# A change to a kernel

A Trainium2 kernel in raw Bass. Each change is traced through the code before it is run; then its result is given, and at the end why.

## The inputs

From the reference program:

~~~python
D_MODEL = 1024
BATCH = 1
SEQ = 512
DEPTH = 2
GRID_W = 64
CTX_LEN = 256
HEAD_DIM = 64
N_Q_HEADS = 8
N_KV_HEADS = 2
GQA_GROUP = N_Q_HEADS // N_KV_HEADS
ATTN_WIDTH = N_Q_HEADS * HEAD_DIM
KV_WIDTH = N_KV_HEADS * HEAD_DIM
CONV_GROUPS = 4
CONV_WIDTH = CONV_GROUPS * 64
CONV_K = 3
FOURIER_GROUPS = 4
FOURIER_GROUP_DIM = 64
FOURIER_WIDTH = FOURIER_GROUPS * FOURIER_GROUP_DIM
N_BRANCHES = 3
D_FF = 4 * D_MODEL
Q_BLOCK = 128
ROPE_THETA = 10000.0
ROPE_HALF = HEAD_DIM // 2
EPS = 1e-6
N_MOD = 6
OFF_B = 0
OFF_C = OFF_B + CONV_WIDTH
OFF_X = OFF_C + CONV_WIDTH
OFF_F = OFF_X + CONV_WIDTH
OFF_Q = OFF_F + FOURIER_WIDTH
OFF_K = OFF_Q + ATTN_WIDTH
OFF_V = OFF_K + KV_WIDTH
OFF_G = OFF_V + KV_WIDTH
IN_WIDTH = OFF_G + N_BRANCHES * D_MODEL
N_EVEN = (DEPTH + 1) // 2
N_ODD = DEPTH // 2
CONF_WIDTH = D_MODEL // 2
CONF_KERNEL = 31
LRU_WIDTH = D_MODEL // 2
LRU_HEADS = 8
LRU_HEAD_DIM = LRU_WIDTH // LRU_HEADS
LRU_CONV = 4
LRU_C = 8.0
AB_OUT = CONF_WIDTH + LRU_WIDTH
def setup_inputs(seed=0):
    out = dict(first_inputs(seed))
    for name, value in second_inputs(seed + 1).items():
        if name != "x":
            out[name + "_2"] = value
    return out
def setup_inputs(seed=0):
    import zlib
    import numpy as np
    out = dict(_drawn_inputs(seed))
    spreads = {}
    factors = {'ctx': 2.874,
     'g_q': 8.0,
     'g_k': 8.0,
     'conf_ln_b_2': 3.896,
     'lru_b_a_2': 22.341,
     'lru_b_x_2': 8.0}
    for name, (base, spread) in spreads.items():
        noise = np.random.default_rng([zlib.crc32(name.encode()), seed]).standard_normal(out[name].shape)
        drawn = base * np.exp(spread * noise) if base else spread * noise
        out[name] = __import__('jax').numpy.asarray(drawn.astype(out[name].dtype))
    for name, factor in factors.items():
        out[name] = (out[name] * factor).astype(out[name].dtype)
    return out
~~~

## The kernel

This version passes the check below. Parts that the changes do not touch are left out, as marked.

~~~python
from contextlib import ExitStack
import numpy as np
import concourse.bass as bass
from concourse import mybir
F32 = mybir.dt.float32
F32R = mybir.dt.float32r
ALU = mybir.AluOpType
ACT = mybir.ActivationFunctionType
AX_X = mybir.AxisListType.X
P = 128
D = 1024
KB = D // P
SEQ = 512
CTX = 256
DEPTH = 2
HEAD = 64
N_HEADS = 8
N_MOD = 6
# ... lines 19 to 21 left out
R = 4
TILE = KB * P
# ... lines 24 to 30 left out
HALF_GROUPS = {(0, "ctx"): (0, 8, 16), (0, "main"): (1, 0, 0), (1, "main"): (1, 0, 0)}
# ... lines 32 to 36 left out
    return max(n for n, (a, b, _) in enumerate(MOD_STEPS) if (a, b) == (i, k))
# ... lines 38 to 41 left out
M_ORDER = (6, 7, 0, 1, 2, 3, 4, 5)
# ... lines 43 to 46 left out
DVE_TAPS = (0,) + tuple(range(17, CONF_WIDTH))
PAD = 16
AB_GATE_TILE = (5, 7, 10, 12)
AB_LRU, AB_GELU, AB_TAPS, AB_TILES = 8, 13, 17, 25
# ... lines 51 to 65 stand in the diff
        ("c", 8), ("c_ctx", 8), ("b_mod0", 48), ("b_mod1", 48),
        ("g1_0", 8), ("g1_1", 8), ("g2_0", 8), ("g2_1", 8),
        ("w_conv0", 6), ("w_conv1", 6), ("gq0", 1), ("gq1", 1), ("gk0", 1), ("gk1", 1),
        ("pre_mix0", 8), ("pre_mix1", 8), ("post_mix0", 8), ("post_mix1", 8),
# ... lines 70 to 73 left out
    ):
        cols[name] = (at, n)
        at += n
    return cols, at
VCOL, N_VCOL = vector_columns()
def plan():
    steps, at = [], 0
    def add(kind, n, layer=0, stream="main"):
# ... lines 82 to 117 left out
def stream_tiles(w):
    out = []
    def cols(m, first, n):
        part = m[:, first:first + n * P].reshape(KB, P, n, P)
# ... lines 122 to 130 left out
    def mix(length):
        half, kts = length // 2, length // 2 // P
        k, rows = np.arange(half), []
        for parity in range(2):
            ang = 2 * np.pi * (np.outer(k, 2 * k + parity) % length) / length
            big = np.stack([np.cos(ang), -np.sin(ang)]) / np.sqrt(length)
            rows.append(big.astype(np.float32).reshape(2 * kts, P, half))
        rows = np.concatenate(rows).transpose(1, 0, 2).reshape(P, -1)
        for i in range(0, rows.shape[1], TILE):
            t = np.zeros((P, TILE), np.float32)
            part = rows[:, i:i + TILE]
# ... lines 142 to 154 stand in the diff
                out.append(np.concatenate(both).reshape(KB, P, P).transpose(1, 0, 2).reshape(P, TILE))
    def lru_gates():
        t = np.zeros((P, 2, 4, P), np.float32)
        for i, name in enumerate(("lru_w_a_2", "lru_w_x_2")):
# ... lines 159 to 161 left out
        return t.reshape(P, TILE)
    def ffn(gate, up, down):
        for first, n in FFN_GROUPS:
# ... lines 165 to 167 left out
            for m in range(KB):
                t = np.zeros((P, TILE), np.float32)
                part = down[first * P:(first + n) * P, m * P:(m + 1) * P]
                t[:, :n * P] = part.reshape(n, P, P).transpose(1, 0, 2).reshape(P, n * P)
                out.append(t)
    for kind, layer, stream, at in plan()[0]:
# ... lines 174 to 190 left out
        elif kind == "merge":
            cols(w["w_in"][layer], 14 * P + 2 * D, 8)
            for m in range(0, KB, 2):
                both = [w["w_attn_out"][layer][:, n * P:(n + 1) * P] for n in (m, m + 1)]
# ... lines 195 to 230 left out
            for h in range(1, 8):
                cols(w["ml_w_in_2"][0], D + h * P, 1)
                cols(w["ml_w_in_2"][0], 2 * D + (h - 1) * P, 1)
            cols(w["ml_w_in_2"][0], 2 * D + 7 * P, 1)
# ... lines 235 to 240 stand in the diff
    def put(name, v):
        at, n = VCOL[name]
        t[:, at:at + n] = np.asarray(v).reshape(n, P).T
    put("c", w["c"])
# ... lines 245 to 286 left out
class Counts:
    def __init__(self):
        self.n, self.i, self.per, self.at = {}, None, {}, {}
    def now(self, sem, more=0):
        n = self.n.get(id(sem), 0) + more
        if self.i is not None and id(sem) in self.per:
            return self.i * self.per[id(sem)] + n
        assert self.i is None or n - more == self.at.get(id(sem), 0), "a count that changes in a loop"
        return n
    def next(self, sem, n=1):
        self.n[id(sem)] = self.n.get(id(sem), 0) + n
        return self.now(sem)
    def enter(self, i, per):
        self.at = dict(self.n)
# ... lines 301 to 307 left out
def build(nc, ws, vecs, mats, ropes, x_in, ctx_in, bv_in, out, upto=None):
    steps, n_tiles = plan()
    if upto is not None:
        n_tiles = steps[upto][3]
        steps = steps[:upto]
    with ExitStack() as stack:
        def sb(name, shape, dt=F32):
            return stack.enter_context(nc.sbuf_tensor(name, shape, dt))
        def sem(name):
            return stack.enter_context(nc.semaphore(name))
        raw = sb("raw", [P, R, TILE])
        w_hi = sb("w_hi", [P, R, TILE], F32R)
        w_lo = sb("w_lo", [P, R, TILE], F32R)
        x = sb("x", [P, KB, SEQ])
        xc = sb("xc", [P, KB, CTX])
        h_hi = sb("h_hi", [P, KB, SEQ], F32R)
        h_lo = sb("h_lo", [P, KB, SEQ], F32R)
        y_hi = sb("y_hi", [P, KB, SEQ], F32R)
        y_lo = sb("y_lo", [P, KB, SEQ], F32R)
        z = sb("z", [P, 16, SEQ])
        kv = sb("kv", [P, 12, SEQ], F32R)
        scr = sb("scr", [P, 4, SEQ])
        vec = sb("vec", [P, N_VCOL])
        mat = sb("mat", [P, 4 * P])
        mod = sb("mod", [P, DEPTH, N_MOD * KB, 2])
        gain = sb("gain", [P, DEPTH, 2, 2, KB])
# ... lines 334 to 341 stand in the diff
        decay = sb("decay", [P, 4])
        unused_root = sb("unused_root", [P, 1])
        unused_exp = sb("unused_exp", [P, 1])
        ones_r = sb("ones_r", [P, P], F32R)
        ident_r = sb("ident_r", [P, P], F32R)
        head_pick = sb("head_pick", [P, P])
        v_bias = sb("v_bias", [P, 8])
        o_bias = sb("o_bias", [P, 8])
        half_b = sb("half_b", [P, 8])
        half_ba = sb("half_ba", [P, 4])
        half_bx = sb("half_bx", [P, 4])
        half_decay = sb("half_decay", [P, 4])
        bank = [stack.enter_context(nc.psum_tensor(f"bank{i}", [P, SEQ], F32)) for i in range(4, 8)]
        ring = stack.enter_context(nc.psum_tensor("ring", [P, R, SEQ], F32))
        ones, ident, head_ones, causal = (mat[:, i * P:(i + 1) * P] for i in range(4))
# ... lines 357 to 393 left out
        lo_ready = sem("lo_ready")
        consts = sem("constants_ready")
# ... lines 396 to 410 left out
        s_silu = sem("conditions_activated")
# ... lines 412 to 420 left out
        s_gate_read = sem("fill_read_by_scalar")
# ... lines 422 to 476 left out
        s_acc = sem("squares_summed")
# ... lines 478 to 482 left out
        s_first_cols = sem("first_mod_columns_ready")
        s_xc_sq = sem("ctx_squares_ready")
        s_first_shift = sem("first_shift_ready")
        s_x_sq = sem("x_squares_ready")
        s_x_added = sem("x_squares_added")
# ... lines 488 to 493 stand in the diff
        s_out = sem("stored")
        block = stack.enter_context(nc.Block())
        def length(stream):
            return SEQ if stream == "main" else CTX
        def x_of(stream):
            return x if stream == "main" else xc
        def first_row(i, half):
            return ring[:, 2 * i + half, :]
# ... lines 502 to 541 left out
        def gate_out(i):
            m, branch = M_ORDER[i // 2], i % 2
            return scr[:, m % 2, :] if branch else z[:, m, :]
        def attn_gate(m):
            return z[:, 12 + m if m < 4 else 4 + m, :]
        class Fill:
            def __init__(self, layer, stream, first, shares):
                self.first, self.T, self.layer, self.of = first, length(stream), layer, HALF_GROUPS[layer, stream][0]
                self.tiles = fill_tiles(layer, stream)
                self.job, self.reader, self.columns = [], [], {}
                n = {"act": 0, "dve": 0}
# ... lines 553 to 580 stand in the diff
                assert len(self.ends) == shares + 1
            def share(self, i):
                return [divmod(s, 8) for s in range(self.ends[i], self.ends[i + 1])]
# ... lines 584 to 590 stand in the diff
            pro, per = shares(stream)
            return Fill(layer, stream, first, pro + per * N_HEADS)
        def branch_read(fl, pair_):
# ... lines 594 to 601 stand in the diff
        def fill_bank(h, i):
            job = 1 + 3 * h + (0 if h == 7 else i)
            return bank[2][:, :] if job % 2 else ring[:, 3, :]
        def turned_bank(h):
# ... lines 606 to 634 left out
        def grouped(eng, n, first, body, C, per=None, size=R):
# ... lines 636 to 651 left out
        def at(ap, block, off):
# ... lines 653 to 656 left out
        def _(sp):
            sp.dma_start(vec[:, :], vecs).then_inc(s_vec, 16)
            for t in range(FIRST):
                if t in FIRST_IN_RING:
                    sp.wait_ge(s_first, FIRST_IN_RING[t] + 1)
                sp.dma_start(first_tile(t), ws[t]).then_inc(s_first_in[t], 16)
                if t == R - 1:
                    sp.dma_start(mat[:, :], mats).then_inc(s_mat, 16)
                if t == 2 * R - 2:
                    sp.dma_start(xc[:, :, :], ctx_in.rearrange("(k p) t -> p k t", p=P)).then_inc(s_ctx, 16)
                    sp.dma_start(bias_rows, bv_in.rearrange("o (h p) -> (o h) p", p=P)).then_inc(s_bv, 16)
            for u, t in enumerate((0, *FIRST_IN_RING)):
# ... lines 669 to 674 stand in the diff
            def loads(a, b):
                with sp.Fori(0, (b - a) // R, 1) as i:
                    for u in range(R):
                        sp.wait_ge(w_ready, i * R + (a + u - R + 1))
                        sp.dma_start(raw[:, u, :], ws[bass.ds(i * R + (a + u), 1)].rearrange("o p n -> (o p) n"))\
                            .then_inc(loaded[u], 16)
            def mod_load(tile):
                if tile >= MOD_BUFFERS:
                    sp.wait_ge(s_mod_read, mod_last(*divmod(tile - MOD_BUFFERS, KB)) + 1)
                sp.dma_start(mod_weights(tile), ws[n_tiles + tile]).then_inc(s_mod_in[tile % MOD_BUFFERS], 16)
# ... lines 685 to 697 left out
            for k in range(KB):
                sp.wait_ge(s_x, 3 * KB + k + 1)
                sp.dma_start(out[k * P:(k + 1) * P, :], x[:, k, :]).then_inc(s_out, 16)
            sp.wait_ge(s_out, 16 * KB)
        @block.scalar
        def _(act):
            C = Counts()
            def split(c, off=0):
# ... lines 706 to 710 left out
                nc.scalar.activation(w_hi[:, t % R, :], raw[:, t % R, :], ACT.Copy).then_inc(w_hi_ready, 1)
            def done(c, off=0):
                act.wait_ge(tile_done, off + (c + 1 + R))
# ... lines 714 to 726 left out
            def upper(n, src, dst, bias=None):
                for k in range(n):
                    act.wait_ge(t_ready, C.next(t_ready))
                    if bias is None:
                        nc.scalar.activation(dst(k), src(k), ACT.Copy).then_inc(hi_ready, 1)
# ... lines 732 to 756 left out
            def ab(first):
# ... lines 758 to 762 left out
                def recurrent_upper(b):
                    act.wait_ge(s_rec, b + 1)
                    nc.scalar.activation(y_hi[:, 4 + b, :], xv[:, b, :], ACT.Copy).then_inc(s_rec_hi, 1)
                def value(n, b):
                    tile(n, z[:, b, :], ACT.Identity, half_b[:, b:b + 1], 0.5)
                def gate(n, b):
                    tile(n, z[:, 4 + b, :], ACT.Tanh, half_b[:, 4 + b:5 + b], 0.5)
                def conv_input_upper(b):
                    act.wait_ge(s_ci, b + 1)
                    nc.scalar.activation(cin_hi[:, b, PAD:], z[:, b, :], ACT.Copy).then_inc(s_ci_hi, 1)
# ... lines 773 to 807 left out
                def lru_upper(b):
                    act.wait_ge(s_lru, b + 1)
                    nc.scalar.activation(y_hi[:, 4 + b, :], xv[:, b, :], ACT.Copy).then_inc(s_lru_hi, 1)
# ... lines 811 to 855 left out
                for b in range(4):
                    act.wait_ge(s_ln, b + 1)
                    nc.scalar.activation(y_hi[:, b, :], z[:, 4 + b, :], ACT.Silu, bias=v("ln_b", b)).then_inc(act_own, 1)
                    C.next(act_own)
                    nc.scalar.activation(z[:, 4 + b, :], z[:, 4 + b, :], ACT.Silu, bias=v("ln_b", b)).then_inc(s_conf_hi, 1)
            def mix_out(layer, first):
                for u in range(KB):
# ... lines 863 to 869 left out
                    nc.scalar.activation(z[:, u, :], ring[:, c % R, :], ACT.Copy).then_inc(evac, 1)
                split(first + KB)
            def residual_parts(i, first, gain):
                begun(first)
                for k in range(KB):
                    act.wait_ge(s_x, C.next(s_x))
                    nc.scalar.activation(h_hi[:, k, :], x[:, k, :], ACT.Copy, scale=v(gain, k)).then_inc(hi_ready, 1)
# ... lines 877 to 879 left out
                for u in range(4):
# ... lines 881 to 883 left out
                    nc.scalar.activation(first_raw(u), ring[:, c % R, :], ACT.Copy).then_inc(post, 1)
                act.wait_ge(ss_ready, C.next(ss_ready))
                column_roots(SEQ)
            def ffn(layer, first):
# ... lines 888 to 891 left out
                nc.scalar.activation(h_rstd, bank[0][:, :], ACT.Copy).then_inc(s_h_rstd, 1)
                split(first + 6)
                for m in range(2):
                    act.wait_ge(s_scaled, scaled_before[i] + m + 1)
                    nc.scalar.activation(scr[:, m, :], scr[:, m, :], ACT.Silu).then_inc(evac, 1)
                for u in range(4, FFN_TILES):
# ... lines 898 to 905 left out
                    nc.scalar.activation(g, g, ACT.Silu).then_inc(evac, 1)
            def query_key_parts(h, first=0, last=4):
# ... lines 908 to 912 left out
                for o, src, scale in parts[first:last]:
                    nc.scalar.activation(o, src, ACT.Copy, scale=scale).then_inc(s_qk_hi, 1)
# ... lines 915 to 930 left out
            def ml_in(first):
# ... lines 932 to 935 left out
                nc.scalar.activation(h_rstd, bank[0][:, :], ACT.Copy).then_inc(s_h_rstd, 1)
                split(first + 5)
                f_rows = slice(32, 40)
                rows = [scr[f_rows, n, :] for n in range(2)]
# ... lines 940 to 956 left out
                nc.scalar.activation(rows[1], rows[1], ACT.Ln, bias=mat[f_rows, 0:1]).then_inc(s_act, 1)
# ... lines 958 to 986 left out
            def step(ins):
                ins.then_inc(act_own, 1)
                act.wait_ge(act_own, C.next(act_own))
            def mlstm(first):
                prod0 = C.now(s_prod)
                def upper_part(n):
# ... lines 993 to 997 left out
                    nc.scalar.activation(kv[:, 8 + 2 * (k % 2), j], scr[:, 2 + k % 2, j], ACT.Copy).then_inc(s_prod_hi, 1)
# ... lines 999 to 1011 left out
                def fill(h, n):
# ... lines 1013 to 1020 left out
                    if t % 2 or h == 7:
                        nc.scalar.activation(z[:, 8 + h, :], fill_bank(h, 1), ACT.Tanh, bias=o_bias[:, h:h + 1],
                                             scale=0.5).then_inc(s_gate_read, 1)
                    else:
                        nc.scalar.activation(z[:, 15, :], fill_bank(h, 0), ACT.Identity, bias=v_bias[:, h + 1:h + 2])\
                            .then_inc(s_gate_read, 1)
# ... lines 1027 to 1064 left out
                for h in range(N_HEADS):
                    act.wait_ge(s_normed, h + 1)
                    nc.scalar.activation(y_hi[:, h, :], head_out(h), ACT.Copy).then_inc(hi_ready, 1)
# ... lines 1068 to 1083 left out
            def first_mod(first):
                def row(i):
                    act.wait_ge(s_first, KB * (2 - i))
                    nc.scalar.activation(first_rows(i)[:, 0, :], first_row(i, 0), ACT.Copy).then_inc(s_first_rows, 1)
                act.wait_ge(s_ctx, 16)
                for k in range(KB):
                    nc.scalar.activation(xc_squares[:, k * CTX:(k + 1) * CTX], xc[:, k, :], ACT.Square).then_inc(s_xc_sq, 1)
# ... lines 1091 to 1102 left out
            def v_tile(stream, c):
# ... lines 1104 to 1106 left out
                nc.scalar.activation(z[:, 13, :T], bank[2][:, :T], ACT.Copy).then_inc(evac, 1)
            def v_upper(stream):
# ... lines 1109 to 1111 left out
                nc.scalar.activation(v_hi[:, kt:kt + T // P, :, 0:HEAD].rearrange("p k g d -> p (k g) d"),
                                     bank[3][:, :T].rearrange("p (k d) -> p k d", d=HEAD),
                                     ACT.Copy).then_inc(hi_ready, 1)
            def head_tile(layer, stream, c, n, ss0):
# ... lines 1116 to 1122 left out
                nc.scalar.activation(z[:, b, :T], ring[:, c % R, :T], ACT.Copy, scale=g).then_inc(evac, 1)
            def head_roots(n, T, ss0, rot0=None):
# ... lines 1125 to 1129 left out
                nc.scalar.activation(scr[:, 0, :w * HEAD].rearrange("p (g d) -> p g d", d=HEAD),
                                     head_rstd(n, w).rearrange("p (g o) -> p g o", o=1).to_broadcast([P, w, HEAD]),
                                     ACT.Copy).then_inc(s_head_rows, 1)
# ... lines 1133 to 1140 left out
            def front(layer, stream, first):
                T, nf = length(stream), mix_tiles(stream)
                def z_tile(c, block):
                    split(c)
                    done(c)
                    nc.scalar.activation(z[:, block, :T], ring[:, c % R, :T], ACT.Copy).then_inc(evac, 1)
# ... lines 1147 to 1156 left out
                for tt in range(T // P):
                    nc.scalar.activation(y_hi[:, 4 + tt, :], bank[tt][:, :], ACT.Copy).then_inc(hi_ready, 1)
# ... lines 1159 to 1183 left out
            def attention(layer, stream, first):
# ... lines 1185 to 1188 left out
                def fill(i):
                    for t, k in fl.share(i):
                        (kind, n), c = fl.tiles[t], first + t
# ... lines 1192 to 1195 left out
                        if kind == "gate":
                            done(c)
                            if n % 2 and n >= 4:
                                act.wait_ge(s_fill_read, read0 + branch_read(fl, n // 4 - 1))
                            if n == 4:
                                act.wait_ge(s_free, C.next(s_free))
# ... lines 1202 to 1211 stand in the diff
                    r, ps = h % 4 * 32, bank[2 + h % 2]
                    nc.scalar.activation(z[s, Z_Q + b, :T], ps[0:HEAD, :T], ACT.Copy).then_inc(s_on, 1)
                    nc.scalar.activation(scr[r:r + 1, 2 + h // 4, :T], ps[HEAD:HEAD + 1, :T], ACT.Copy)\
                        .then_inc(s_on, 1)
                def shift(h):
                    act.wait_ge(s_mrow, C.next(s_mrow))
                    act.wait_ge(s_q, C.next(s_q, 2))
                    nc.scalar.activation(y_lo[SHIFT:SHIFT + 1, 6 + h % 2, :T], bank[2 + h % 2][0:1, :T], ACT.Copy,
# ... lines 1220 to 1283 left out
            def merge(layer, stream, first):
                T = length(stream)
                def gate(m):
# ... lines 1287 to 1298 left out
                for j in range(4):
                    split(first + KB + j)
                    for m in (2 * j, 2 * j + 1):
                        act.wait_ge(t_ready, C.next(t_ready))
                        nc.scalar.activation(h_hi[:, m, :T], z[:, m, :T], ACT.Copy, scale=0.5).then_inc(hi_ready, 1)
# ... lines 1304 to 1321 left out
            def kv_norm1(first):
# ... lines 1323 to 1327 left out
                nc.scalar.activation(ctx_k_square, ring[:, first % R, :CTX], ACT.Square).then_inc(sq_ready, 1)
                nc.scalar.activation(z[:, CTX_K, :CTX], ring[:, first % R, :CTX], ACT.Copy, scale=v("gk1")).then_inc(evac, 1)
                norm(1, "main", first, 0)
                done(first + 1)
                nc.scalar.activation(z[:, 13, :CTX], ring[:, (first + 1) % R, :CTX], ACT.Copy).then_inc(evac, 1)
                split(first + 1)
            def kv_tail():
                head_roots(0, CTX, C.now(ss_ready))
                v_upper("ctx")
                C.next(ss_ready)
            act.sem_inc(w_hi_ready, FIRST)
            act.wait_ge(s_vec, 16)
# ... lines 1340 to 1346 stand in the diff
            for n, (kind, layer, stream, first) in enumerate(steps):
                if kind == "mod":
                    first_mod(first + FIRST)
                elif kind == "x_roots":
# ... lines 1351 to 1386 left out
        def _(pe):
# ... lines 1388 to 1433 left out
            def x_spread():
                pe.wait_ge(s_x_rstd, 1)
                for tt in range(SEQ // P):
                    m = nc.tensor.matmul(bank[3][:, tt * P:(tt + 1) * P], first_main[:, tt:tt + 1].to_broadcast([P, P]),
                                         ident, start=True, stop=True)
                m.then_inc(s_x_spread, 1)
            def column_sums(T, is_summed, at_block, done=ss_ready):
                for k in range(1 if is_summed else KB):
                    if is_summed:
                        pe.wait_ge(s_acc, C.next(s_acc))
# ... lines 1444 to 1449 left out
                    m.then_inc(done, 1)
            def spread_rstd(T, spread):
                pe.wait_ge(s_rstd, C.next(s_rstd))
                for tt in range(T // P):
                    m = nc.tensor.matmul(spread[:, tt * P:(tt + 1) * P], rstd_cols[:, tt:tt + 1].to_broadcast([P, P]),
                                         ident, start=True, stop=True)
# ... lines 1456 to 1458 left out
            def first_mod():
                def columns(i):
# ... lines 1461 to 1464 left out
                    m.then_inc(s_first_cols, 1)
                pe.wait_ge(s_silu, 1)
                for t in range(FIRST):
                    i, k = 1 - t // KB, t % KB
                    pe.wait_ge(s_first_in[t], 16)
                    quad = slice(32 * (k % 4), 32 * (k % 4) + 32)
                    for half in range(2):
                        m = nc.tensor.matmul(first_row(i, half)[quad, :], c_wide[:, k, :],
                                             first_tile(t)[:, half * SEQ:(half + 1) * SEQ], start=k < 4, stop=k >= 4)
                    m.then_inc(s_first, 1)
                    if t == KB + 2:
                        pe.wait_ge(s_mat, 16)
                        pe.wait_ge(consts, 2)
                        pe.wait_ge(s_bv, 16)
                        column_sums(CTX, True, 0)
                        C.next(root_ready, CTX // P)
                        nc.tensor.matmul(bias_columns, bias_rows, ident[0:8, 0:8], start=True, stop=True)
                    if t == KB + 3:
                        columns(1)
# ... lines 1484 to 1490 stand in the diff
                    m = nc.tensor.matmul(bank[3][:, tt:tt + 1], x_total[:, tt // 2, tt % 2 * P:(tt % 2 + 1) * P],
                                         ones[:, 0:1], start=True, stop=True)
                m.then_inc(s_x_sum, 1)
            def v_turned(stream, at_post):
                T = length(stream)
                pe.wait_ge(post, at_post)
                for tt in range(T // P):
                    s = slice(tt * P, (tt + 1) * P)
                    m = nc.tensor.matmul(bank[3][:, s], z[:, 13, s], ident, start=True, stop=True)
# ... lines 1500 to 1535 left out
            def front(layer, stream, first):
# ... lines 1537 to 1561 left out
                half, nkt = T // 2, T // 2 // P
# ... lines 1563 to 1601 left out
            def attention(layer, stream, first):
# ... lines 1603 to 1612 left out
                def bank_free(job):
                    if job >= 2:
                        by, n = fl.reader[job - 2]
                        if by == "act":
                            pe.wait_ge(s_gate_read, act0 + n)
                        else:
                            pe.wait_ge(s_fill_read, dve0 + n)
                def fill(i):
                    for t, k in fl.share(i):
                        (kind, n), c, job = fl.tiles[t], first + t, fl.job[t]
                        if k == 0:
                            pe.wait_ge(w_ready, c + 1)
                        if kind == "gate":
# ... lines 1626 to 1632 stand in the diff
                                bank_free(job + k // 2)
                            b = (0, 1, 2, 3)[k % 4]
                            m = three(fl.bank(job + k // 2), *w(c, k), y_hi[:, b, :T], y_lo[:, b, :T],
# ... lines 1636 to 1657 stand in the diff
                    if qt == 0:
                        pe.wait_ge(s_q, C.next(s_q, 2))
                    n = C.next(s_score) - score0
                    if n > slots:
                        pe.wait_ge(s_max, max0 + n - slots)
                    q = slice(qt * P, (qt + 1) * P)
# ... lines 1664 to 1690 left out
                def values(h, n):
                    g = h // 4
                    k = C.next(s_p)
                    pe.wait_ge(s_p, k)
                    b = 4 + (k - 1) % 2
                    m = three(bank[2 + h % 2][:, :T], v_hi[:, kts[n], g, :], v_lo[:, kts[n], g, :],
                              y_hi[:, b, :T], y_lo[:, b, :T], n == 0, n == len(kts) - 1)
                    m.then_inc(s_pv, 1)
# ... lines 1699 to 1817 left out
            def ab(first):
# ... lines 1819 to 1880 left out
                for tt in range(4):
                    m = nc.tensor.matmul(bank[2][:, tt * P:(tt + 1) * P], rstd_cols[:, tt:tt + 1].to_broadcast([P, P]),
                                         ident, start=True, stop=True)
# ... lines 1884 to 1891 left out
            def last_norm(first, spread):
                keep_warm(first, WARM_POST[0])
                for part in range(2):
                    pe.wait_ge(s_acc, C.next(s_acc))
# ... lines 1896 to 1936 left out
            def deferred_spread():
                pe.wait_ge(s_rstd, C.next(s_rstd))
                for tt in range(4):
                    m = nc.tensor.matmul(bank[0][:, tt * P:(tt + 1) * P], rstd_cols[:, tt:tt + 1].to_broadcast([P, P]),
                                         ident, start=True, stop=True)
# ... lines 1942 to 1975 left out
            def mlstm(first):
# ... lines 1977 to 1979 left out
                def v_turned(h):
                    if h:
                        pe.wait_ge(s_gate_read, gate0 + 2 * h - 1)
# ... lines 1983 to 1986 left out
                def fill(h, steps):
                    for s in steps:
                        t, k = 2 * h + s // 8, s % 8
                        c, gate = first + t, t % 2 or h == 7
                        if k == 0:
                            pe.wait_ge(w_ready, c + 1)
                            if h == 7:
                                pe.wait_ge(s_gate_read, gate0 + 14)
                            elif gate:
                                pe.wait_ge(s_fill_read, fill0 + h + 1)
                            elif h:
                                pe.wait_ge(s_gate_read, gate0 + 2 * h)
# ... lines 1999 to 2015 left out
                def values(h, n):
                    k = C.next(s_p)
                    pe.wait_ge(s_prod_hi, k - p0)
                    pe.wait_ge(s_p, k)
                    if n == 0:
                        pe.wait_ge(s_fill_read, fill0 + h + 1)
                    if n == 0 and h:
                        pe.wait_ge(s_on, C.next(s_on))
                        pe.wait_ge(s_gated, h)
                        pe.wait_ge(s_den, h)
                    b = 8 + 2 * ((k - p0 - 1) % 2)
                    vb, vc = 2 * n + h // 4, slice(h % 4 * P, (h % 4 + 1) * P)
                    j = slice(n * P, SEQ)
                    three(ring[:, 2, j], h_hi[:, vb, vc], h_lo[:, vb, vc], kv[:, b, j], kv[:, b + 1, j], n == 0, n == 3)
                    nc.tensor.matmul(bank[3][0:32, j], ones_r[:, 0:32], kv[:, b, j], start=n == 0, stop=False)
                    nc.tensor.matmul(bank[3][0:32, j], ones_r[:, 0:32], kv[:, b + 1, j], start=False, stop=n == 3)\
                        .then_inc(s_pv, 1)
                def total(h):
# ... lines 2034 to 2146 left out
        def _(dve):
            C = Counts()
            def step(ins, sem=dve_own):
                ins.then_inc(sem, 1)
                dve.wait_ge(sem, C.next(sem))
# ... lines 2152 to 2157 left out
            def done(c, off=0):
                dve.wait_ge(tile_done, off + (c + 1 + R))
            def f(ap):
                return ap.bitcast(F32)
            def lower_w(c, off=0):
# ... lines 2163 to 2167 left out
                nc.vector.tensor_tensor(w_lo[:, u, :], raw[:, u, :], f(w_hi[:, u, :]), ALU.subtract).then_inc(w_ready, 1)
# ... lines 2169 to 2177 left out
            def both(src, hi, lo):
                step(nc.vector.tensor_copy(hi, src))
                step(nc.vector.tensor_tensor(lo, src, f(hi), ALU.subtract), lo_ready)
# ... lines 2181 to 2226 left out
            def add_squares(src, T, start=False, at_block=2):
                total = scr[:, at_block, :T]
# ... lines 2229 to 2233 left out
            def squares_done():
                dve.sem_inc(s_acc, 1)
# ... lines 2236 to 2246 left out
            def first_added(i):
                dve.wait_ge(s_first_cols, 2 - i)
# ... lines 2249 to 2391 left out
            def attention(layer, stream, first):
# ... lines 2393 to 2398 left out
                def fill(i):
                    for t, k in fl.share(i):
# ... lines 2401 to 2403 left out
                        if kind == "branch" and k % 2:
                            m, branch = M_ORDER[2 * n + k // 4], k // 2 % 2
# ... lines 2406 to 2409 left out
                            dve.wait_ge(s_gate_read, gate0 + gate_read(fl, 4 * n + k // 2))
# ... lines 2411 to 2426 left out
                def maxima(h, qt):
# ... lines 2428 to 2431 left out
                    nc.vector.reduce_max(mx[:, h % 2, qt:qt + 1], view[:, 0:n_kt * P], AX_X).then_inc(s_max, 1)
# ... lines 2433 to 2455 left out
                for h in range(N_HEADS):
# ... lines 2457 to 2481 left out
                    if h == N_HEADS - 2:
                        dve.sem_inc(post, len(fl.tiles) - R + 1)
# ... lines 2484 to 2496 left out
                dve.sem_inc(post, R - 1 if main else len(fl.tiles))
# ... lines 2498 to 2554 left out
            def ff(layer, stream, first):
                T = length(stream)
                def mod_step(u):
# ... lines 2558 to 2573 left out
                    if u == 50:
                        dve.wait_ge(root_ready, C.now(root_ready))
                        nc.vector.reciprocal(rstd_cols[:, :CTX // P], first_roots("ctx")[:, :CTX // P]).then_inc(s_rstd, 1)
# ... lines 2577 to 2972 left out
            def mlstm(first):
                prod0 = C.now(s_prod)
                def weights(h, n):
# ... lines 2976 to 2988 left out
                def numerator(h):
                    dve.wait_ge(s_pv, C.next(s_pv, 4))
                    dve.wait_ge(s_thr, C.next(s_thr, 16))
                    total = bank[3][one_row, :]
# ... lines 2993 to 2995 left out
                    dve.wait_ge(s_gate_read, gate0 + (2 * h + 2 if h < 7 else 15))
# ... lines 2997 to 3064 left out
            step(nc.vector.memset(c_wide[:, :, :], 0.0))
            step(nc.vector.memset(eps[:, :], EPS), consts)
            step(nc.vector.memset(f(k_one[HEAD:SHIFT, :, :]), 0.0))
# ... lines 3068 to 3079 stand in the diff
                step(nc.vector.tensor_tensor(head_pick[:, g * HEAD:(g + 1) * HEAD],
                                             ident[:, 32 * g:32 * g + 1].to_broadcast([P, HEAD]),
                                             ident[:, HEAD + 32 * g:HEAD + 32 * g + 1].to_broadcast([P, HEAD]), ALU.add))
            dve.wait_ge(s_vec, 16)
            dve.wait_ge(s_lam, 1)
            lam = vec[:, VCOL["lru_lam"][0]:VCOL["lru_lam"][0] + 4]
# ... lines 3086 to 3102 left out
            for kind, layer, stream, first in steps:
# ... lines 3104 to 3108 left out
                elif kind == "norm1" and (layer, stream) == (0, "ctx"):
                    dve.wait_ge(root_ready, C.next(root_ready, CTX // P))
# ... lines 3111 to 3151 left out
        "ws": stream_tiles(w), "vecs": vector_table(w), "mats": mats, "ropes": ropes,
# ... lines 3153 to 3165 left out
~~~

## The check

Each version is built for the chip and then run in the instruction-level simulator with its race detector on. The run must end, and the outputs must be finite and agree with the reference within bounds. A version can fail by a data race, a semaphore race, a deadlock, NaN or inf, wrong values, a read of memory that it has not written, or a refusal by the build. The simulator fills memory that was never written with NaN and refuses most reads of bytes that still belong to an earlier tile. The race detector takes semaphore waits and drains, with what follows from them, as order. Queue order serves between TensorE's matmuls and transposes, except in the row-tile case below; on another engine it does not order a compute instruction's write after an earlier compute instruction's read, whatever the distance. It also counts as data races, when nothing orders them, two engines on one PSUM bank and 32-partition quadrant, reads included; two matmuls from different row tiles of one tiling mode into one bank and quadrant; and two Pool instructions in which different Q7 cores both read or both write the same 16 partitions, the cores being counted from each operand's start partition. A wait on an engine's compute instruction covers its earlier compute instructions. Most reads of SBUF or PSUM bytes last written under another tensor's name are refused, padding included.

## Change 1, to the kernel above

~~~diff
--- before.py
+++ after.py
@@ -51,15 +51,15 @@
 def mix_tiles(stream):
     return 2 if stream == "main" else 1
 def fill_tiles(layer, stream):
-    of, g0, n = HALF_GROUPS[layer, stream]
     out = []
     for i in range(16):
         out.append(("gate", i))
-        for g in range(g0 + n * i // 16, g0 + n * (i + 1) // 16):
-            out += [("mod", 2 * g), ("mod", 2 * g + 1)]
         if i % 4 == 3:
             out.append(("branch", i // 4))
     return out
+def mod_pairs(layer, stream):
+    _, g0, n = HALF_GROUPS[layer, stream]
+    return [range(g0 + n * i // 16, g0 + n * (i + 1) // 16) for i in range(16)]
 def vector_columns():
     cols, at = {}, 0
     for name, n in (
@@ -142,13 +142,10 @@
             t[:, :part.shape[1]] = part
             out.append(t)
     def fill(layer, stream):
-        w_in, of = w["w_in"][layer], HALF_GROUPS[layer, stream][0]
+        w_in = w["w_in"][layer]
         for kind, i in fill_tiles(layer, stream):
             if kind == "gate":
                 cols(w_in, 14 * P + i % 2 * D + M_ORDER[i // 2] * P, 1)
-            elif kind == "mod":
-                part = w["w_mod"][of][i % 2 * 512:(i % 2 + 1) * 512, i // 2 * 256:(i // 2 + 1) * 256]
-                out.append(part.reshape(4, P, 256).transpose(1, 0, 2).reshape(P, TILE))
             else:
                 both = [np.concatenate([w["w_conv_out"][layer], w["w_four_out"][layer]])[:, m * P:(m + 1) * P]
                         for m in M_ORDER[2 * i:2 * i + 2]]
@@ -235,6 +232,11 @@
     for i in range(N_MOD):
         for k in range(KB):
             out.append(w["w_mod"][1][k * P:(k + 1) * P, i * D:(i + 1) * D])
+    for pairs in mod_pairs(0, "ctx"):
+        for g in pairs:
+            for half in range(2):
+                part = w["w_mod"][0][half * 512:(half + 1) * 512, g * 256:(g + 1) * 256]
+                out.append(part.reshape(4, P, 256).transpose(1, 0, 2).reshape(P, TILE))
     return np.ascontiguousarray(np.stack(out), dtype=np.float32)
 def vector_table(w):
     t = np.zeros((P, N_VCOL), np.float32)
@@ -334,8 +336,6 @@
         c_act = sb("c_act", [P, 16])
         c_wide = scr[:, 1, CTX:].rearrange("p (k c) -> p k c", k=KB)
         quad_pair = sb("quad_pair", [P, 2])
-        c_parts = sb("c_parts", [P, KB, 4], F32R)
-        pair = sb("pair", [4, 2])
         mx = sb("mx", [P, 2, 4], F32R)
         small = sb("small", [P, 64])
         eps = sb("eps", [P, 1])
@@ -488,6 +488,8 @@
         s_x_sum = sem("x_squares_summed")
         s_x_root = sem("x_roots_ready")
         s_mod_cols = sem("mod_columns_ready")
+        s_pair_in = [sem(f"mod_pair_half_loaded{o}") for o in range(2)]
+        s_pair_done = sem("mod_pair_multiplied")
         s_mod_in = [sem(f"mod_weights_loaded{i}") for i in range(MOD_BUFFERS)]
         s_mod_read = sem("mod_weights_used")
         s_chunk_sum = sem("mod_products_summed")
@@ -553,28 +555,29 @@
                 def job(by):
                     n[by] += 1
                     self.reader.append((by, n[by]))
-                due = None
+                due, self.pairs = None, {}
                 for t, (kind, i) in enumerate(self.tiles):
-                    if kind != "mod" or i % 2 == 0:
-                        self.job.append(len(self.reader))
-                        for _ in range(4 if kind == "branch" else 1):
-                            job("dve" if kind == "branch" else "act")
-                    else:
-                        self.job.append(self.job[-1])
+                    self.job.append(len(self.reader))
+                    for _ in range(4 if kind == "branch" else 1):
+                        job("dve" if kind == "branch" else "act")
                     if due is not None and (kind == "gate" or t == len(self.tiles) - 1):
                         self.columns[t] = (due, len(self.reader))
                         job("dve")
                         due = None
-                    if kind == "mod" and i % 2:
-                        due = i // 2
+                    if kind == "gate":
+                        for g in mod_pairs(layer, stream)[i]:
+                            assert due is None
+                            self.pairs[t] = (g, len(self.pairs), len(self.reader))
+                            job("act")
+                            due = g
                 assert due is None
                 self.n_act, self.n_dve = n["act"], n["dve"]
-                cost = {"gate": 8 * 3 * self.T, "branch": 8 * 3 * self.T, "mod": 8 * 256}
-                total = sum(cost[kind] for kind, _ in self.tiles)
+                cost = [8 * 3 * self.T + (8 * 384 if t in self.pairs else 0) for t in range(len(self.tiles))]
+                total = sum(cost)
                 self.ends, at = [0], 0
-                for t, (kind, _) in enumerate(self.tiles):
+                for t in range(len(self.tiles)):
                     for k in range(8):
-                        at += cost[kind] / 8
+                        at += cost[t] / 8
                         while len(self.ends) < shares and at >= total * len(self.ends) / shares:
                             self.ends.append(8 * t + k + 1)
                 self.ends.append(8 * len(self.tiles))
@@ -584,7 +587,7 @@
             def bank(self, job):
                 return ring[:, 2 + job % 2, :self.T]
             def rows(self, half):
-                return z[0:4, 15, half % 2 * 256:(half % 2 + 1) * 256]
+                return z[:, 15, half % 2 * 256:(half % 2 + 1) * 256]
         def shares(stream):
             return (5, 7) if stream == "main" else (3, 3)
         def fill_of(layer, stream, first):
@@ -594,8 +597,14 @@
             t = fl.tiles.index(("branch", pair_))
             return fl.reader[fl.job[t] + 3][1]
         def rows_read(fl, half):
-            t = fl.tiles.index(("mod", 2 * half))
-            return fl.reader[fl.job[t]][1]
+            return next(fl.reader[job][1] for g, _, job in fl.pairs.values() if g == half)
+        def pair_weights(kb):
+            return z[:, 6 + kb, CTX:]
+        def pair_load(eng, n):
+            a = n_tiles + N_MOD * KB + 2 * n
+            for o in range(2):
+                eng.dma_start(z[:, 6 + 4 * o:10 + 4 * o, CTX:], ws[a + o].rearrange("p (q n) -> p q n", q=4))\
+                    .then_inc(s_pair_in[o], 16)
         def gate_read(fl, i):
             t = fl.tiles.index(("gate", i))
             return fl.reader[fl.job[t]][1]
@@ -669,6 +678,9 @@
                 sp.wait_ge(s_first, t + 1)
                 sp.dma_start(raw[:, u, :], ws[FIRST + u]).then_inc(loaded[u], 16)
             sp.dma_start(x[:, :, :], x_in.rearrange("(k p) t -> p k t", p=P)).then_inc(s_in, 16)
+            sp.wait_ge(s_acc, 1)
+            sp.wait_ge(s_first_cols, 2)
+            pair_load(sp, 0)
             def load(t, at_index, after):
                 sp.wait_ge(w_ready, after)
                 sp.dma_start(raw[:, t % R, :], at_index).then_inc(loaded[t % R], 16)
@@ -1202,10 +1214,12 @@
                             nc.scalar.activation(gate_out(n)[:, :T], fl.bank(fl.job[t])[:, :], ACT.Tanh,
                                                  scale=0.5)\
                                 .then_inc(s_gate_read, 1)
-                        elif kind == "mod" and n % 2:
-                            done(c)
-                            nc.scalar.activation(fl.rows(n // 2), fl.bank(fl.job[t])[0:4, 0:256],
-                                                 ACT.Copy).then_inc(s_gate_read, 1)
+                        if t in fl.pairs:
+                            g, i, job = fl.pairs[t]
+                            act.wait_ge(s_pair_done, i + 1)
+                            nc.scalar.activation(fl.rows(g), fl.bank(job)[:, 0:256], ACT.Copy).then_inc(s_gate_read, 1)
+                            if i + 1 < len(fl.pairs):
+                                pair_load(act, i + 1)
                 def unnormed(h):
                     b, s = h // 2, slice(h % 2 * HEAD, (h % 2 + 1) * HEAD)
                     act.wait_ge(s_pv, pv0 + (h + 1) * n_kt)
@@ -1340,7 +1354,7 @@
             act.wait_ge(consts, 1)
             nc.scalar.activation(c_wide[:, :, 0:2], vec[:, 0:16].rearrange("p (s k) -> p k s", s=2), ACT.Silu)\
                 .then_inc(s_silu, 1)
-            nc.scalar.activation(c_act[:, :], vec[:, 0:16], ACT.Silu).then_inc(s_silu, 1)
+            nc.scalar.activation(c_act[:, :], vec[:, 0:16], ACT.Silu)
             lam = vec[:, VCOL["lru_lam"][0]:VCOL["lru_lam"][0] + 4]
             step(nc.scalar.activation(small[:, 0:4], lam, ACT.Abs))
             nc.scalar.activation(small[:, 4:8], small[:, 0:4], ACT.Exp, scale=-1.0).then_inc(s_lam, 1)
@@ -1484,7 +1498,6 @@
                     if t == KB + 4:
                         spread_rstd(CTX, bank[0])
                 columns(0)
-                pe.wait_ge(lo_ready, C.next(lo_ready))
             def x_sums():
                 pe.wait_ge(s_x_added, KB)
                 for tt in range(4):
@@ -1626,7 +1639,7 @@
                             if k == 0:
                                 bank_free(job)
                             m = three(fl.bank(job), *w(c, k), h_hi[:, k, :T], h_lo[:, k, :T], k == 0, k == 7)
-                        elif kind == "branch":
+                        else:
                             if (n, k) == (0, 0):
                                 pe.wait_ge(lo_ready, y_four + 2)
                             if k % 2 == 0:
@@ -1636,22 +1649,27 @@
                                       k % 2 == 0, k % 2 == 1)
                             if k in (1, 3, 5):
                                 m.then_inc(s_part, 1)
-                        else:
-                            if (n % 2, k) == (0, 0):
-                                bank_free(job)
-                            weights = (w_hi, w_lo)[k % 2][:, c % R, k // 2 * 256:(k // 2 + 1) * 256]
-                            m = nc.tensor.matmul(fl.bank(job)[0:4, 0:256], c_parts[:, n % 2 * 4 + k // 2, :], weights,
-                                                 start=(n % 2, k) == (0, 0), stop=(n % 2, k) == (1, 7))
                         if k == 7:
                             m.then_inc(tile_done, 1)
                             if t in fl.columns:
                                 columns(*fl.columns[t])
+                            if t in fl.pairs:
+                                mod_pair(*fl.pairs[t])
+                def mod_pair(g, i, job):
+                    bank_free(job)
+                    for kb in range(KB):
+                        if kb % 4 == 0:
+                            pe.wait_ge(s_pair_in[kb // 4], 16 * (i + 1))
+                        quad = slice(kb % 4 * 32, kb % 4 * 32 + 32)
+                        m = nc.tensor.matmul(fl.bank(job)[quad, 0:256], c_wide[:, kb, :], pair_weights(kb),
+                                             start=kb < 4, stop=kb >= 4)
+                    m.then_inc(s_pair_done, 1)
                 def columns(half, job):
                     bank_free(job)
                     pe.wait_ge(s_gate_read, act0 + rows_read(fl, half))
                     for j in range(2):
                         m = nc.tensor.matmul(fl.bank(job)[:, 2 * j:2 * j + 2], fl.rows(half)[:, j * P:(j + 1) * P],
-                                             pair[:, :], start=True, stop=True)
+                                             quad_pair[:, :], start=True, stop=True)
                     m.then_inc(s_mod_cols, 1)
                 def scores(h, qt):
                     g, s = h // 4, 6 + h % 2
@@ -3068,12 +3086,9 @@
             step(nc.vector.memset(f(k_one[SHIFT:SHIFT + 1, :, :]), 1.0))
             step(nc.vector.memset(f(v_hi[:, :, :, HEAD:P]), 1.0))
             step(nc.vector.memset(f(v_lo[:, :, :, HEAD:P]), 0.0))
-            dve.wait_ge(s_silu, 2)
-            c_in = c_act[:, :].rearrange("p (s k) -> p k s", s=2)
-            both(c_in, c_parts[:, :, 0:2], c_parts[:, :, 2:4])
             dve.wait_ge(s_mat, 16)
-            step(nc.vector.tensor_reduce(quad_pair[:, :], ident.rearrange("p (j c) -> p c j", j=4)[:, 0:2, :], AX_X, ALU.add))
-            step(nc.vector.tensor_tensor(pair[:, :], ident[0:4, 0:2], ident[0:4, 2:4], ALU.add), consts)
+            step(nc.vector.tensor_reduce(quad_pair[:, :], ident.rearrange("p (j c) -> p c j", j=4)[:, 0:2, :], AX_X, ALU.add),
+                 consts)
             step(nc.vector.tensor_copy(ones_r[:, :], ones))
             step(nc.vector.tensor_copy(ident_r[:, :], ident))
             for g in range(2):
~~~

### Trace

1. The diff, hunk by hunk.
 - `fill_tiles` drops "mod" tiles; `mod_pairs` lists the column groups per gate.
 - `stream_tiles`: mod weights leave the fill and go to the end of `ws`.
 - `c_parts` and `pair` are removed; `s_pair_in[0..1]` and `s_pair_done` are added.
 - `Fill`: `pairs`, job numbers and share costs change.
 - `rows` becomes 128 partitions of z block 15; `rows_read`, `pair_weights` and `pair_load` use z blocks 6 to 13, columns 256 to 511.
 - SP: first pair load after `s_acc` 1 and `s_first_cols` 2.
 - ACT: reads each pair and issues the next load; the second `s_silu` increment goes.
 - PE: one `lo_ready` wait goes; `mod_pair` is added; `columns` uses `quad_pair`.
 - DVE: the `s_silu` wait, the `c_parts` split and `pair` go; `consts` moves to `quad_pair`.

2. Tile counts. `HALF_GROUPS[0,"ctx"]` is (0, 8, 16), so gate i has the one group 8+i. The fill has 16+4 = 20 tiles, formerly 52. The drop of 32 is a multiple of R = 4, so raw ring slots keep their phase. The main streams have n = 0 and no pairs. `dve.sem_inc(post, len(fl.tiles) - R + 1)` follows the length. The plan's own use of `fill_tiles` is left out.

3. Weight order. Tiles are appended for g = 8..23, half 0 then 1, after 48 layer-1 tiles. `a = n_tiles + N_MOD * KB + 2 * n` selects pair n, and `ws[a + o]` is [128, 4*256] into `z[:, 6 + 4*o:10 + 4*o, CTX:]`, [128, 4, 256]. For o = 1 the blocks are 10..13. `pair_weights(kb)` is block 6+kb, rows kb*128 onward of `w_mod`. Shapes and contents agree.

4. Shares. A gate costs 6144+3072 = 9216 and a branch 6144, so the total is 172032. Context has 3+3*8 = 27 shares of about 6371.6. Each k step adds 1152 or 768, less than a share, so 26 thresholds give 26 appends, then the final one: 28 entries, as the assert demands.

5. Job order. In `Fill`, t=0 gives gate job 0 and pair job 1. At t=1: gate 2, columns(8) 3, pair 4. PE at k == 7 runs `columns` before `mod_pair`, matching. At t=4 (branch 0) four DVE jobs come, and columns stay due until the next gate. At t=19, the last branch, columns(23) follows its four jobs; `due` ends None. ACT numbers alternate gate, pair, matching its issue order.

6. Could ACT block PE by waiting on `s_pair_done`? Pair job 4 needs reader 2, the gate activation ACT issues just before that wait. Columns job 3 needs reader 1, the earlier pair's activation. After a branch that a gate follows, columns need the last DVE branch read; a gate exceeds one share in cost, so that branch ended in an earlier share. The pair's DMA was issued by ACT one pair earlier, or by SP. No cycle appears in these lines; part of the DVE loop order is left out.

7. Pair DMA semaphores. Pair 0 brings each `s_pair_in[o]` to 16. PE waits 16*(i+1) on half 0 at kb 0 and half 1 at kb 4. ACT issues load i+1 only after `s_pair_done` i+1, on the last matmul, which follows both waits. Hence no two loads share a count in flight, and weights are not overwritten while read. The last pair (i = 15) issues none.

8. Does SP hang? It waits for the context squares and for `columns(0)`. All FIRST tiles, `mat`, `xc`, bias rows, four raw tiles and x are issued before. `columns(0)` needs first rows from ACT after `s_first` 16, fed by those loads. The visible dependencies resolve.

9. Is z[:, 6:14, CTX:] free? Context work printed uses `:T` with T = 256: `z_tile`, `v_tile`, `unnormed`, `gate_out(n)[:, :T]`. Early tenants lie behind the two SP waits if they are first tiles, rows or context squares. Main-stream x squares and the mod buffers have unprinted addresses; that cannot be settled.

10. Is `c_wide` alive at attention? It is `scr[:, 1, CTX:]`, formerly needed only through `first_mod`. Printed context writes to scr use `:T`, block 0, or rows of blocks 2 and 3; `add_squares` defaults to block 2. Full-width writes to block 1 (`gate_out`, FFN) are sliced to T or come later. `x_total`'s address is unprinted, so a residue of doubt stays.

11. `mod_pair` arithmetic. lhsT `c_wide[:, kb, :]` is [128, 32], two live columns and 30 zeros; rhs is [128, 256] fp32. The output quadrant 32*(kb%4) starts at kb < 4 and accumulates once. The Trainium skill's PSUM page gives `first_mm` clearing per bank and written quadrant, so four quadrants in one bank stand apart. All contraction is 128 rows, so no row tiles differ. All 128 output partitions are written before ACT reads them.

12. `columns`: `quad_pair[p, c]` is 1 where p%32 == c, so contracting 128 rows sums the four quadrants into two columns, correctly. ACT rewrites `rows(g)` only after the pair of g+2, issued by PE after `columns(g)`; the completion wait covers it. Rows in z block 15 already spanned both 256-column halves on partitions 0:4; attention's printed block users are elsewhere, and `attn_gate(3)` belongs to merge, behind later PE work.

13. Removed waits. DVE's `s_silu` 2 also ordered `c_act`. ACT writes `c_act` before the Exp carrying `s_lam`, and DVE still runs `dve.wait_ge(s_lam, 1)`; a wait on an engine's compute instruction covers its earlier compute instructions. PE's lost `lo_ready` wait and DVE's lost `both` each remove one count, so both engines' Counts stay in step. `consts` still reaches 2, now on `quad_pair`, before PE's `consts` 2. `pair` and `c_parts` have no printed reader left.

14. Operand legality: fp32 matmul of SBUF operands into ring, ACT reading PSUM into SBUF, and DMA from the ACT queue are all legal. SBUF shrinks.

15. No fault follows from the printed lines. The riskiest new access is the late read of `c_wide` with the pair weights in z's upper half; the T-limited slices and the SP waits on `s_acc` and `s_first_cols` close it as far as shown. The version should pass, and a data race with an unprinted tenant would be the likeliest alternative.

Verdict before the run: it passes the check (chance of passing: 71 in 100).

### Result

The version passed the check. It also gave the right result on a Trainium2 chip.

## Why change 1 passed

A near version deadlocked:

~~~text
DeadlockException: Deadlock detected!
simulate(): machine quiescent with 18 timeline(s) still parked — deadlock:
  Core 0: DVE waits for ACT, ACT waits for PE, PE waits for DVE.
  The program has branches, so an instruction said to be still to come may never run.
  Core 0: DVE is stuck at I-19449 (EventSemaphore, just before kernel.py:2338): evac (Sem113) is 0 and must be >= 1. ACT I-482 (Activation, kernel.py:1158) would add 1, but ACT is stuck at it; 175 more instructions would add to it.
[cut]
~~~

From that version to this one:

~~~diff
--- before.py
+++ after.py
@@ -1499,5 +1499,4 @@
                         spread_rstd(CTX, bank[0])
                 columns(0)
-                pe.wait_ge(lo_ready, C.next(lo_ready))
             def x_sums():
                 pe.wait_ge(s_x_added, KB)
~~~

The easiest break was in the counts on `lo_ready`. Change 1 removes `both(c_in, c_parts[:, :, 0:2], c_parts[:, :, 2:4])` from the DVE. That `both` ends in `step(nc.vector.tensor_tensor(lo, src, f(hi), ALU.subtract), lo_ready)`, so one increment goes. PE held the matching `pe.wait_ge(lo_ready, C.next(lo_ready))` after `columns(0)` in `first_mod`. This version removes that line too, so wait and increment leave together and both engines' `Counts` agree.

The near version differs only by keeping that PE line. PE would then ask for `lo_ready` 1 at the end of `first_mod`, with the setup increment gone. The message says "DVE waits for ACT, ACT waits for PE, PE waits for DVE", with DVE at `evac` 0, which ACT I-482 would raise. PE's own line is cut. Since the one-line difference removes the deadlock, the extra `lo_ready` count holds PE, either at this wait or at a later `lo_ready` wait whose target it raises by one; the message as printed does not tell which. The DVE increment of `lo_ready` that PE lacks would then lie behind the `evac` wait (likely; those lines are left out).

The deciding rule comes from the code: a wait target counted by `C.next` must lose its step when its increment is removed.

The trace in hindsight. The forecast was right. Step 13 decided it: the lost PE wait and the DVE's lost `both` "each remove one count". `both` has one `lo_ready` increment and the PE line asks for one, so that holds, and the near version's deadlock confirms it.

One detail of step 1 is false: `rows_read` uses no z block, as it returns the reader number of the pair's job; only `pair_weights` and `pair_load` use z blocks 6 to 13. Nothing later rests on it. Recounted: 16 + 4 = 20 tiles against 52, total cost 172032, 27 shares of about 6371.6, 28 entries in `ends`, `consts` still 2.

Steps 9 and 10 rested on left-out lines (the mod buffers, x squares and `x_total` addresses), and step 6 on part of the DVE order. The pass settles these for the checker, and the correct chip result agrees.

To carry over. When a setup computation that increments a counted semaphore is removed, find each engine's wait that counted that increment and check that it leaves in the same change, as `lo_ready` does here on DVE and PE.
